# Hybrid block: chunked delta-rule recurrence, forgetting attention, gated merge, MLP

A Trainium2 kernel in Tile, and a series of changes to it. Each change is traced through the code, then its result is given.

The kernel splits fp32 operands into high and low F32R parts and forms most large products from three matmul passes, with results in 512-column PSUM tiles. Projections, a recurrence over nine 64-column chunks per pair of heads, and forgetting attention are written as Python generators; `Turns` picks the next one using time estimates from `Clock`, and that fixes the order in which instructions are written. Tile then tracks reads and writes of every tile, inserts all waits, and hands out the slots of each tag. The recurrence inverts triangular 64-by-64 blocks and carries a state from chunk to chunk, while `forget` turns gate logits into a cumulative sum in `fF_d`. The tail merges both branches through gates and runs an MLP whose second product uses seven block products.

## The inputs

The reference program's inputs, by name, type and shape:

~~~text
x: float32 [1, 512, 1024]
meta: float32 [16, 1024]
norm_mix: float32 [1, 1024]
w_in: float32 [1, 1024, 5384]
b_gate: float32 [1, 2048]
b_f: float32 [1, 8]
tm_mu: float32 [1, 1792]
w0: float32 [1, 512]
w_lora_up: float32 [1, 64, 512]
a0: float32 [1, 512]
a_lora_up: float32 [1, 64, 512]
g_lora_up: float32 [1, 128, 512]
k_k: float32 [1, 512]
k_a: float32 [1, 512]
r_k: float32 [1, 8, 64]
lnx_g: float32 [1, 512]
lnx_b: float32 [1, 512]
q_gain: float32 [1, 64]
k_gain: float32 [1, 64]
w_out_rw: float32 [1, 512, 1024]
w_out_fx: float32 [1, 512, 1024]
w_o: float32 [1, 1024, 1024]
norm_mlp: float32 [1, 1024]
w_up: float32 [1, 1024, 4096]
w_down: float32 [1, 4096, 1024]
~~~

## The kernel

This version passes the check below. Parts that the changes do not touch are left out, as marked.

~~~python
import bisect
import math
from contextlib import ExitStack, nullcontext
import concourse.bass as bass
import concourse.tile as tile
from concourse import mybir
from concourse._compat import with_exitstack
F32 = mybir.dt.float32
F32R = mybir.dt.float32r
BF16 = mybir.dt.bfloat16
I32 = mybir.dt.int32
AF = mybir.ActivationFunctionType
ALU = mybir.AluOpType
AX = mybir.AxisListType
PSUM = bass.MemoryType.PSUM
DRAM = bass.MemoryType.DRAM
T = 528
NM = 16
S = 512
TP = 576
PADT = TP - T
NCH = 9
HT = T // 2
KB = 8
CDEC = math.exp(-0.5)
SLICES = (4, 4, 4, 4)
FIRST = (0, 4, 8, 12)
SLOTS = ("L0", "L1", "bkT", "Bm")
C_MU = 0
C_W0 = 14
C_A0 = 18
C_KK = 22
C_KA = 26
C_RK = 30
C_LG = 34
C_LB = 38
C_QG = 42
C_KG = 43
C_BG = 44
C_BF = 60
C_GN = 61
C_FL = 69
N_PAR = C_FL + 64
B_LORA = 0
B_GD = 1
B_PAIR = 2
B_GATE = 2 + 24
def bc(ap, dim, n):
    shape = list(ap.shape)
    shape.insert(dim, n)
    return ap.unsqueeze(dim).to_broadcast(shape)
class Clock:
    SLACK = 0.15
    HOP = 0.15
    RATE = {"DVE": (0.18, 1.06e-3), "Activation": (0.25, 0.85e-3), "Pool": (0.30, 2.1e-3)}
    def __init__(self, nc):
        self.nc = nc
        self.seen = len(nc.cur_bb.bb.instructions)
        self.pe = 0.0
        self.form = None
        self.urgent = False
        self.spans, self.w, self.r, self.free, self.rings = {}, {}, {}, {}, {}
    def last(self, name):
        return max(self.w.get(name, 0.0), self.r.get(name, 0.0))
    def ring(self, tag, n, bufs):
        ring = self.rings.get(tag, [])
        return max([self.last(ring[j]) for j in range(len(ring) - bufs, len(ring) - bufs + n) if 0 <= j < len(ring)] + [0.0])
    def ready(self, *aps):
        return max([self.w.get(a.tensor.name, 0.0) for a in aps] + [0.0])
    def book(self, eng, at, cost):
        sp = self.spans.setdefault(eng, [])
        for j in range(max(bisect.bisect_left(sp, (at, at)) - 1, 0), len(sp)):
            if sp[j][0] - at >= cost or (self.urgent and sp[j][0] > at):
                break
            at = max(at, sp[j][1])
        bisect.insort(sp, (at, at + cost))
        return at
    def read(self):
        new = self.nc.cur_bb.bb.instructions[self.seen:]
        self.seen += len(new)
        for x in new:
# ... lines 82 to 92 left out
            out = outs[0].tensor.name
            eng = "Pool" if out.startswith("wlo") else str(x.engine).split(".")[-1]
            def cols(a):
                return math.prod(n for _, n in a.ap[1:])
            deps = max([self.w.get(n, 0.0) for n in names] + [self.free.get(out, 0.0)])
            if eng == "PE":
                n = cols(outs[0])
                rows, width = x.tile_size
                if ins[0].dtype == F32R:
                    cost = n / 2400 + 0.013
                else:
# ... lines 104 to 108 left out
            else:
                size = max([cols(a) for a in outs + (ins if "Reduce" in str(x.opcode) else [])])
                if eng in self.RATE and "DMA" not in str(x.opcode):
                    fixed, per = self.RATE[eng]
                    end = self.book(eng, max(deps, self.last(out)), fixed + per * size) + fixed + per * size
                else:
                    cost = 0.3 + size * 128 * 4 / 2.0e5
                    end = self.book("DMA", max(deps, self.last(out)), cost) + cost + 2.0
            for o in outs:
                self.w[o.tensor.name] = max(self.w.get(o.tensor.name, 0.0), end + self.HOP)
            for n in names:
                self.r[n] = max(self.r.get(n, 0.0), end + self.HOP)
class Event:
    done = False
class Turns:
    ROOM = {0: 0.0, 1: 0.8, 2: 1.5, 3: 1.5, 4: 2.5, 8: 0.5}
    def __init__(self, tc, clock):
        self.tc, self.clock, self.streams, self.count = tc, clock, [], 0
    def add(self, rank, stream):
        self.count += 1
        self.streams.append([rank, self.count, stream, None])
        self.streams.sort(key=lambda s: s[:2])
# ... lines 131 to 151 left out
def kernel_body(ctx, tc, ht, x, win, par, cst, gain, lora, wout, wo, wup, wdn, out, dbg=None):
# ... lines 153 to 156 left out
    V, G, A = nc.vector, nc.gpsimd, nc.scalar
    def dump(name, ap):
        if name in dbg:
            nc.sync.dma_start(dbg[name], ap)
    cp = ctx.enter_context(tc.tile_pool(name="cp", bufs=1))
    wp = ctx.enter_context(tc.tile_pool(name="wp", bufs=2))
    dr = ctx.enter_context(tc.tile_pool(name="dr", bufs=1, space=DRAM))
    cs = cp.tile([128, 544], F32, name="cs")
    pr = cp.tile([128, N_PAR], F32, name="pr")
    ident, ones_blk, tmask, cmask = (cs[:, 128 * i:128 * i + 128] for i in range(4))
    mask16 = cs[:, 512:]
    pr1 = cp.tile([128, 14], F32, name="pr1")
    prh = cp.tile([128, 4, 4], F32, name="prh")
    qg8 = cp.tile([128, 1], F32, name="qg8")
    eps = cp.tile([128, 1], F32, name="eps")
    even = cp.tile([128, 2], F32, name="even")
    smask = cp.tile([128, NCH, 64], BF16, name="smask")
    def rsqrt(x, pool, tag, shape, iters=3):
        y = pool.tile(shape, F32, name=tag + "y", tag=tag + "y")
        w = pool.tile(shape, F32, name=tag + "w", tag=tag + "w")
# ... lines 177 to 187 left out
    def load_h(src, low, tag, bufs):
        raw = wp.tile([128, 512], F32, name=tag + "raw", bufs=bufs[0])
        asked.append(nc.sync.dma_start(raw, src))
        hi = wp.tile([128, 512], F32R, name=tag + "hi", bufs=bufs[1])
        lo = wp.tile([128, 512], F32R, name=tag + "lo", bufs=bufs[2])
        casts.append((A.copy(hi, raw), low.tensor_tensor(lo, raw, hi.bitcast(F32), ALU.subtract)))
        return hi, lo
    def load_w(src, low=(V, V)):
        return [load_h(src[:, 512 * j:512 * j + 512], low[j], "w", (4, 4, 4)) for j in range(2)]
    def wk(w, k):
        return [x[:, 128 * (k % 4):128 * (k % 4) + 128] for x in w[k // 4]]
    def after(ins, prev):
        tc.add_manual_dep(ins.ins, prev.ins.name, mybir.DependencyInfo(mybir.DependencyClass.NoSync, mybir.DependencyReason.DATA),
                          reason="one accumulation at a time")
    table = {"tanh": [], "pin": None}
    def tanh(*args, **kw):
        x = act(*args, func=AF.Tanh, **kw)
        table["tanh"].append(x)
        return x
    def pinned(prev):
        if table["tanh"] or table["pin"] is None:
            p = nc.scalar.preload_act_table_set("natural_log_exp_and_others")
            after(p, prev)
            for x in table["tanh"]:
                after(p, x)
            table["tanh"], table["pin"] = [], p
        return table["pin"]
    def split(hi, lo, x):
        return A.copy(hi, x), V.tensor_tensor(lo, x, hi.bitcast(F32), ALU.subtract)
    def passes(w, x):
        return ((w[0], x[0]), (w[0], x[1]), (w[1], x[0]))
    yp = ctx.enter_context(tc.tile_pool(name="yp", bufs=1))
    kp = ctx.enter_context(tc.tile_pool(name="kp", bufs=1))
    ps = ctx.enter_context(tc.tile_pool(name="ps", bufs=2, space=PSUM))
    gates_d = [dr.tile([128, S], F32, name=f"gd{i}") for i in range(16)]
    ys = {}
    quarters = [[wdn[i][256 * c:256 * c + 256] for c in range(8)] for i in range(4)]
    with ExitStack() as st:
        up = st.enter_context(tc.tile_pool(name="up", bufs=1))
        def ppj(tag):
            return ps.tile([128, 512], F32, name="pj", tag=tag, bufs=2 if tag == "pj" else 1)
        def psm(name="psm"):
            return ps.tile([128, 512], F32, name=name, tag="sm", bufs=4)
        uhi, ulo = (up.tile([128, KB, TP], F32R, name=name)[:, :, PADT:] for name in ("uhi", "ulo"))
        U = (uhi, ulo)
        SEQ = ((NM, T),)
        rp = st.enter_context(tc.tile_pool(name="rp", bufs=1))
        def tshift(blk, dst, tag="tm"):
            tm = rp.tile([128, 1 + T], F32, name="tm", tag=tag)
            V.memset(tm[:, 0:1], 0.0)
            def evac(po, sl):
                act(tm[:, sl.start + 1:sl.stop + 1], po, AF.Copy, scale=pr[:, C_MU + blk:C_MU + blk + 1])
                return V.scalar_tensor_tensor(dst[:, sl], po, pr1[:, blk:blk + 1], tm[:, sl], ALU.mult, ALU.add)
            return evac
        V.memset(eps, 1e-6)
        tiny = rp.tile([128, 1], F32, name="tiny")
        primed, last = {}, {}
        ck = Clock(nc)
        nc.scalar.preload_act_table_set("natural_log_exp_and_others")
        lhi = up.tile([128, 2, T], F32R, name="lhi")
        llo = up.tile([128, 2, T], F32R, name="llo")
        fF = kp.tile([8, T], F32, name="fF", tag="Bm", bufs=2)
        fF_d = dr.tile([8, T], F32, name="fF_d")
        f0 = kp.tile([8, T], F32, name="f0", tag="L0", bufs=2)
        f1 = kp.tile([8, T], F32, name="f1", tag="L1", bufs=2)
        lfs = [rp.tile([128, TP], F32, name=f"lf{i}", tag=("okk", "orr")[i]) for i in range(2)]
        lf, gf = (x[:, :T] for x in lfs)
        with tc.tile_pool(name="xp", bufs=2) as xp:
            ones = xp.tile([128, 128], F32, name="ones", bufs=1)
            V.memset(ones, 1.0)
            xt = [yp.tile([128, KB, HT], F32, name=f"xt{t}", tag=("y_rw", "y_fx")[t]) for t in range(2)]
            nc.sync.dma_start(pr, par)
            for c in range(4):
                nc.sync.dma_start(xt[0][:, 2 * c:2 * c + 2, :].rearrange("p a b -> p (a b)"), ht[0, c])
            raws = []
            for blk in (B_LORA, B_GD, B_PAIR + 3):
# ... lines 264 to 266 left out
                for j in range(2):
                    raw = wp.tile([128, 512], F32, name="wraw", bufs=4)
# ... lines 269 to 271 left out
            ohi, olo = ([xp.tile([128, 512], F32R, name=f"{name}{i}", bufs=1) for i in range(4)] for name in ("ohi", "olo"))
            primed[B_PAIR + 3] = [[wp.tile([128, 512], F32R, name=name, bufs=4) for name in ("whi", "wlo")] for j in range(2)]
# ... lines 274 to 276 left out
            wf = xp.tile([128, KB, 32], F32, name="wf", bufs=1)
            pick = xp.tile([128, 8], F32, name="pick", bufs=1)
# ... lines 279 to 281 left out
            part = [xp.tile([128, HT], F32, name=f"part{i}", bufs=1) for i in range(3)]
            rss = [xp.tile([128, HT], F32, name="rs", bufs=2) for t in range(2)]
            sqs = {}
            def high(i):
                A.copy(ohi[i], raws[i])
            def rest(i):
                V.tensor_tensor(olo[i], raws[i], ohi[i].bitcast(F32), ALU.subtract)
            def square(t, c):
                sqs[t, c] = sq = xp.tile([128, 2, HT], F32, name="sq", bufs=4)
                act(sq, xt[t][:, chunks[c], :], AF.Square)
            def group(po, c, k, a, b):
                g = 2 * (c % 2) + k
                mm(po[32 * g:32 * g + 32], a, b, start=c < 2, stop=c > 1)
            def gate(t, c):
                for k in range(2):
                    group(col[t][1], c, k, wf[:, 2 * c + k, :], xt[t][:, 2 * c + k, :])
            def root(t):
                act(rss[t], col[t][0], AF.Ln, bias=eps, scale=1.0 / 1024 / (1, 32)[t])
                act(rss[t], rss[t], AF.Exp, scale=-0.5)
            def scaled(t, c):
                for k in range(2 * c, 2 * c + 2):
                    V.scalar_tensor_tensor(xt[t][:, k, :], xt[t][:, k, :], pr[:, C_GN + k:C_GN + k + 1], rss[t], ALU.mult, ALU.mult)
            def upper(t, c):
                return A.copy(uhi[:, chunks[c], tks[t]], xt[t][:, chunks[c], :])
            def lower(t, c):
                return V.tensor_tensor(ulo[:, chunks[c], tks[t]], xt[t][:, chunks[c], :], uhi[:, chunks[c], tks[t]].bitcast(F32), ALU.subtract)
            def products(t, c):
                for q, po in enumerate(pos[t]):
                    for k in range(2 * c, 2 * c + 2):
                        i = 2 * q + k // 4
                        for n, (a, b) in enumerate(passes((ohi[i], olo[i]), U)):
                            mm(po, a[:, 128 * (k % 4):128 * (k % 4) + 128], b[:, k, tks[t]], start=k + n == 0, stop=k == 7 and n == 2)
            ET = mybir.EngineType
# ... lines 315 to 397 left out
        y_rw = yp.tile([128, 4, S], F32, name="y_rw")
        y_fx = yp.tile([128, 4, S], F32, name="y_fx")
# ... lines 400 to 412 left out
        fp = st.enter_context(tc.tile_pool(name="fp", bufs=1))
        Tt = rp.tile([128, NCH, 2, 64], F32, name="Tt")
# ... lines 415 to 418 left out
        def banks(n):
            return ck.ring("sm", n, 4)
        chains, lent = [0], []
        def block_bank():
            free = [(ck.ring("pj", 1, 2), 0, "pj")]
            if not chains[0]:
                free += [(ck.ring(tag, 1, 1), 1, tag) for tag in ("ch", "py")]
            return min(free)
        jobs = []
        count = [0]
        def ask(rank, blk, begin, parts=((0, HT), (HT, T)), need=None):
            ev = Event()
            jobs.append((rank, count[0], blk, begin, parts, ev, need))
            jobs.sort(key=lambda j: j[:2])
            count[0] += 1
            return ev
        def fetch(job):
# ... lines 436 to 438 left out
            for j in range(2):
                raw = wp.tile([128, 512], F32, name="wraw", bufs=4)
# ... lines 441 to 443 left out
        def convert(job, raws):
# ... lines 445 to 447 left out
            for raw in raws:
                hi = wp.tile([128, 512], F32R, name="whi", bufs=4)
                lo = wp.tile([128, 512], F32R, name="wlo", bufs=4)
# ... lines 451 to 488 left out
        def gate_job(i):
            def begin():
                def evac(po, sl):
                    gt = fp.tile([128, S], F32, name="gt")
                    act(gt, po, AF.Identity, bias=pr[:, C_BG + i:C_BG + i + 1])
                    A.dma_start(gates_d[i], gt)
                return evac
# ... lines 496 to 500 left out
        def two(j, k):
            ys[4 * j + k] = t = kp.tile([128, 2, S], F32R, name="ys", tag=SLOTS[(4 * j + k) // 2], bufs=2)
            return t[:, 0, :], t[:, 1, :]
# ... lines 504 to 511 left out
            for k in range(2, 4):
                split(*two(0, k), y_rw[:, k, :])
        forgot = Event()
        def forget():
            s_ = act(f0, f0, AF.Identity, bias=pr[:8, C_BF:C_BF + 1])
            V.scalar_tensor_tensor(f1, f0, -1.0, f0, ALU.mult, ALU.max)
            pin = pinned(s_)
            after(act(f1, f1, AF.Exp, scale=-1.0), pin)
            after(act(f1, f1, AF.Ln, bias=1.0), pin)
            V.scalar_tensor_tensor(f1, f0, 0.0, f1, ALU.min, ALU.subtract)
            V.memset(f0, 1.0)
            V.tensor_tensor_scan(fF, f0, f1, 0.0, ALU.mult, ALU.subtract)
            nc.sync.dma_start(fF_d, fF)
            forgot.done = True
        class Fox:
            WHOLE = ((0, HT), (HT, T))
            def __init__(self, p):
                self.b0 = B_PAIR + 6 * p
                self.q_done, self.k_done, self.v_done = (Event() for i in range(3))
            def ask_normed(self, i, parts, name, need):
                d = {}
                def begin():
                    c0 = parts[0][0]
                    d["f"] = f = fp.tile([128, T - c0], F32, name=name, bufs=2)
                    d["sq"] = sq = fp.tile([128, T], F32, name="fsq", tag="fsq", bufs=2)
                    def evac(po, sl):
                        d["s"] = act(sq[:, sl], po, AF.Square)
                        A.copy(f[:, sl.start - c0:sl.stop - c0], po)
                    return evac
                d["in"] = ask(2, self.b0 + i, begin, parts, need)
                return d
            def ask(self, need_q=None, need_k=None):
                self.dq = self.ask_normed(0, SEQ, "qa", need_q)
                self.dk = self.ask_normed(1, self.WHOLE, "ka", need_k)
            def ask_values(self):
                def begin():
                    self.v = fp.tile([128, T], F32, name="vf", tag="fsq", bufs=2)
                    return lambda po, sl: A.copy(self.v[:, sl], po)
                self.v_in = ask(2, self.b0 + 2, begin, need=self.q_done)
            def normed(self, d, parts, gcol):
                yield d["in"]
                f, sq = d["f"], d["sq"]
                yield lambda: max(ck.ready(sq), banks(len(parts)))
                pin = None
                for a0, a1 in parts:
                    pq = psm("pssq")[:, :a1 - a0]
                    mm(pq, ones_blk, sq[:, a0:a1], start=True, stop=True)
                    pin = pin or pinned(d["s"])
                    after(act(sq[:, a0:a1], pq, AF.Ln, bias=eps, scale=1.0 / 64), pin)
                c0 = parts[0][0]
                act(sq[:, c0:], sq[:, c0:], AF.Exp, scale=-0.5)
                V.scalar_tensor_tensor(f, f, gcol, sq[:, c0:], ALU.mult, ALU.mult)
                return f
        def fox_features():
            fox = [Fox(p) for p in range(4)]
            fox[0].ask()
            fox[0].ask_values()
            fox[1].ask(fox[0].k_done, fox[0].v_done)
            for p, x in enumerate(fox):
                if p > 1:
                    yield fox_near[p - 2]
                    x.ask(fox_done[p - 2])
                if p > 0:
                    x.ask_values()
                q = yield from x.normed(x.dq, SEQ, qg8)
                x.q_done.done = True
                k = yield from x.normed(x.dk, x.WHOLE, pr[:, C_KG:C_KG + 1])
                x.k_done.done = True
                yield x.v_in
                yield lambda: max(ck.ready(x.v), banks(2))
                vt = fp.tile([128, 4, 128], F32, name="vt", bufs=2)
                vm = fp.tile([48, 128], F32, name="vm", bufs=2)
                pv = psm("pv")
                for j in range(4):
                    nc.tensor.transpose(pv[:, 128 * j:128 * j + 128], x.v[:, NM + 128 * j:NM + 128 * j + 128], ident)
                A.copy(vt.rearrange("p a b -> p (a b)"), pv)
                pvm = psm("pvm")
                nc.tensor.transpose(pvm[:16, :128], x.v[:, :NM], ident)
                for e, hs in enumerate(hss):
                    A.copy(vm[32 * e:32 * e + 16, hs], pvm[:16, hs])
                x.v_done.done = True
                yield forgot
                fox_tiles[p] = q, k, vt, vm
                fox_ready[p].done = True
        def attention():
            pms = [fp.tile([128, 48], F32, name=f"pm{i}") for i in range(2)]
            for pm in pms:
                G.memset(pm, 0.0)
            for p in range(4):
# ... lines 601 to 603 left out
                pT = [fp.tile([128, 10, 128], F32, name=f"pT{e}") for e in range(2)]
                pTm = fp.tile([48, S], F32, name="pTm")
                for e in range(2):
                    nF = fp.tile([128, T], F32, name=f"nF{e}")
                    nc.sync.dma_start(nF, fF_d[2 * p + e:2 * p + e + 1, :].to_broadcast([128, T]))
                    along.append(nF)
                def scored(i):
# ... lines 611 to 620 left out
                    for e in range(2):
                        pe = fp.tile([128, T if i % 2 else T - 128], F32, name=f"pe{i % 2}", bufs=2)
                        nm = fp.tile([128, 2], F32, name="nm", bufs=3)
# ... lines 624 to 629 left out
                        rsum = fp.tile([128, 1], F32, name="rsum", bufs=3)
# ... lines 631 to 683 left out
        def v9(t):
            return t.rearrange("p (a b) -> p a b", b=64)
        def pad(t):
            G.memset(t[:, :PADT], 0.0)
            return t[:, PADT:]
        lora_line = [(0, 0), (1, 0), (2, 0), (0, 1), (1, 1), (3, 0), (2, 1), (3, 1)]
        lora_raws = {}
        def fetch_lora():
            if lora_line:
                p, part = lora_line.pop(0)
                raw = rp.tile([128, 128], F32, name="lraw", bufs=2)
                nc.sync.dma_start(raw, lora[p][:, 128 * part:128 * part + 128])
                lora_raws[p, part] = raw
        fetch_lora()
        fetch_lora()
        def load_lora(p, part, bufs):
            raw = lora_raws.pop((p, part))
            lw = [wp.tile([128, 128], F32R, name=f"lw{part}{i}", bufs=bufs) for i in range(2)]
# ... lines 702 to 706 left out
        class Pair:
            def __init__(self, p):
                self.p, self.b0 = p, B_PAIR + 6 * p + 3
            def col(self, base):
                return pr[:, base + self.p:base + self.p + 1]
            def ask_block(self, name, i, bufs=1, need=None):
                def begin():
                    t = rp.tile([128, TP], F32, name=name, bufs=bufs)
                    setattr(self, name, t)
                    return tshift(3 * self.p + i, pad(t))
                return ask(1, self.b0 + i, begin, need=need)
            def ask_keys(self, need=None):
                self.k_in = self.ask_block("okk", 0, need=need)
                self.r_in = self.ask_block("orr", 1, need=need)
            def ask_values(self, need=None):
                self.v_in = self.ask_block("ov", 2, 2, need=need)
            def decay(self):
                p = self.p
                lw = load_lora(p, 0, 1)
                self.sg = sg = rp.tile([128, TP], F32, name="sg")
                self.tha = rp.tile([128, TP], F32, name="tha")
                dst = [pad(sg), pad(self.tha)]
                for a0, a1 in ((0, HT), (HT, T)):
                    yield lambda: max(ck.ready(lhi, llo, *lw), banks(2))
                    pos = [psm("pup")[:, :HT] for i in range(2)]
                    for n, (wi, xi) in enumerate(((0, 0), (0, 1), (1, 0))):
                        for po, hs in zip(pos, hss):
                            mm(po, lw[wi][hs], (lhi, llo)[xi][hs, 0, a0:a1], start=n == 0, stop=n == 2)
                    for i in range(2):
                        tanh(dst[i][:, a0:a1], pos[i], bias=prh[:, i, p:p + 1], scale=0.5)
                V.tensor_scalar(dst[0], dst[0], 0.5, 0.5, ALU.mult, ALU.add)
                self.lc = lc = rp.tile([128, TP], F32, name="lc")
                V.tensor_tensor_scan(lc, smask.rearrange("p a b -> p (a b)"), sg, 0.0, ALU.mult, ALU.add)
                self.P = P = rp.tile([128, NCH, 64], F32, name="P")
                act(P.rearrange("p a b -> p (a b)"), lc, AF.Exp, scale=-CDEC)
                act(lc, lc, AF.Exp, scale=CDEC)
                self.pend = rp.tile([128, NCH], F32, name="pend", bufs=4)
                V.tensor_copy(self.pend, P[:, :, 63])
            def keys(self):
                p = self.p
                okr, thr, kp, pinv = self.okk[:, PADT:], self.tha[:, PADT:], self.sg, v9(self.lc)
                self.sq = sq = rp.tile([128, TP], F32, name="sq")
# ... lines 749 to 756 left out
                act(sq[:, :T], sq[:, :T], AF.Exp, scale=-0.5)
                V.tensor_scalar(kp[:, PADT:], thr, prh[:, 2, p:p + 1], prh[:, 3, p:p + 1], ALU.mult, ALU.add)
                V.tensor_tensor(kp[:, PADT:], kp[:, PADT:], okr, ALU.mult)
                V.scalar_tensor_tensor(okr, okr, self.col(C_KK), sq[:, :T], ALU.mult, ALU.mult)
                kkn, kp3, tha3 = v9(self.okk), v9(kp), v9(self.tha)
                self.BK = BK = rp.tile([128, NCH, 2, 64], F32, name="BK", tag="BK")
                self.KT = KT = rp.tile([128, NCH, 2, 64], F32, name="KT", tag="KT")
# ... lines 764 to 767 left out
            def rows(self):
                kkn, r3, P = v9(self.okk), v9(self.orr), self.P
                self.L = l0, l1 = [kp.tile([128, NCH, 128], F32, name=f"L{e}", bufs=2) for e in range(2)]
                V.scalar_tensor_tensor(l0[:, :, 1:64], kkn[:, :, 1:64], -1.0, P[:, :, 0:63], ALU.mult, ALU.mult)
                V.tensor_scalar(l0[:, :, 0:1], kkn[:, :, 0:1], -1.0, None, ALU.mult)
                A.copy(l1[hss[1], :, :64], l0[hss[1], :, :64])
                V.tensor_tensor(l0[:, :, 64:128], r3, P, ALU.mult)
                A.copy(l1[hss[1], :, 64:], l0[hss[1], :, 64:])
                G.tensor_tensor(self.sq[:, :S], self.orr[:, 64:], self.sg[:, 64:], ALU.mult)
            def bonus(self):
                rkb = rp.tile([128, 128], F32, name="rkb", tag="yT")
                after(V.tensor_scalar(rkb, ones_blk, self.col(C_RK), None, ALU.mult), last["DVE"])
                yield lambda: max(ck.ready(rkb, self.sq), banks(1))
                bp = psm("pbn")
                mm(bp, rkb, self.sq[:, :S], start=True, stop=True)
                self.bv = bv = rp.tile([128, S], F32, name="bv", bufs=2)
                V.tensor_tensor(bv, bp, self.ov[:, 64:], ALU.mult)
                act(bv, bv, AF.Identity, bias=self.col(C_LB))
            def scores(self):
                BK, L, KT = self.BK, self.L, self.KT
                self.bkT = bkT = kp.tile([128, NCH, 128], F32, name="bkT", bufs=2)
                self.Bm = Bm = kp.tile([128, NCH, 128], F32, name="Bm", bufs=2)
                for c0 in range(0, NCH, 3):
                    yield lambda: max(ck.ready(BK, *L) if c0 == 0 else 0.0, banks(2))
                    sb, sk = [psm("psr").rearrange("p (a b) -> p a b", b=128) for e in range(2)]
                    for j in range(3):
                        for sp, row, turn in ((sb, 0, 1), (sk, 1, -1)):
                            for (e, hs), os in zip(enumerate(hss), hss[::turn]):
                                mm(sp[os, j, :], BK[hs, c0 + j, row, :], L[e][hs, c0 + j, :], start=True, stop=True)
                    V.tensor_tensor(Bm[:, c0:c0 + 3, :], sb[:, :3, :], bc(tmask, 1, 3), ALU.mult)
                    for e, os in enumerate(hss[::-1]):
                        V.tensor_tensor(L[e][os, c0:c0 + 3, :], sk[os, :3, :], bc(tmask[os], 1, 3), ALU.mult)
                    yield lambda: max(ck.ready(KT), banks(1))
                    pb = psm("pbt").rearrange("p (a b) -> p a b", b=128)
                    for c in range(c0, c0 + 3):
                        nc.tensor.transpose(pb[:, c - c0, :], KT[:, c, :, :].rearrange("p a b -> p (a b)"), ident)
                    A.copy(bkT[:, c0:c0 + 3, :64], pb[:, :3, :64])
                    for hs, os in zip(hss, hss[::-1]):
                        A.copy(bkT[hs, c0:c0 + 3, 64:], pb[os, :3, 64:])
        def inverse(g, Bms, late):
            n2 = 2 * NCH
            Ain = rp.tile([128, 32, 32], F32, name="Ain", tag="Ain")
            G.memset(Ain[:, :, n2:], 0.0)
            AX_ = [rp.tile([128, 1152], F32, name=f"AX{i}", tag=("BK", "KT")[i]) for i in range(2)]
# ... lines 812 to 819 left out
            def blocks16(i):
                two = AX_[i][:, :1056].rearrange("p (b x) -> p b x", b=2)[:, :, :512]
                return two.rearrange("p b (t i) -> p b t i", i=32)[:, :, :16, :16]
            At2, X2 = blocks16(0), blocks16(1)
            tmp = rp.tile([128, 256], F32, name="tmp", tag="yT")
# ... lines 825 to 829 left out
            TT = rp.tile([128, 32, 32], F32, name="TT", tag="Ain")
# ... lines 831 to 836 left out
            LIVE = NCH - 1
            Dn, W2 = (AX_[i][:, :64 * LIVE].rearrange("p (a b) -> p a b", b=32) for i in (1, 0))
            V.tensor_copy(Dn, At[:, :, 2:n2].rearrange("p t n -> p n t"))
            qs = [slice(32 * q, 32 * q + 32) for q in range(4)]
            cells = [(2 * c + pr_ - 2, pr_, c) for c in range(1, NCH) for pr_ in range(2)]
            def half(q):
                return qs[q % 2]
            def bank(name):
                return psm(name).rearrange("p (a b) -> p a b", b=32)
            yield lambda: max(ck.ready(Dn), banks(1))
            p1 = bank("pw")
            for n, pr_, c in cells:
                for q in range(4):
                    mm(p1[qs[q], n, :], Bms[pr_][qs[q], c, half(q)], Dn[qs[q], n, :], start=True, stop=True)
            V.tensor_tensor(W2, p1, bc(mask16, 1, 2 * LIVE), ALU.mult)
            yield lambda: max(ck.ready(W2, Tt), banks(2))
            p1, p2 = bank("pw"), bank("pw")
            for n, pr_, c in cells:
                for e, hs in enumerate(hss):
                    mm(p1[hs, n, :], Tt[qs[2 * e], c, pr_, :], W2[qs[2 * e], n, :], start=True, stop=True)
            for n, pr_, c in cells:
                for q in range(4):
                    mm(p2[qs[q], n, :], W2[qs[q], n, :], Tt[qs[q], c, pr_, half(q)], start=True, stop=True)
            V.tensor_tensor(Dn, Dn, p1, ALU.add)
            T2 = Tc[:, 2:, :]
            for odd in range(2):
                to = T2[:, :, 32 * odd:32 * odd + 32]
                V.scalar_tensor_tensor(to, p2, even[:, odd:odd + 1], to, ALU.mult, ALU.add)
            W = rp.tile([128, 2 * LIVE, 32], F32, name="W", tag="orr")
            chains[0] += 1
            late()
            yield lambda: max(ck.ready(Dn, Tt), banks(1))
            p1 = bank("pw")
            for n, pr_, c in cells:
                for q in (0, 2):
                    mm(p1[qs[q + 1], n, :], Bms[pr_][qs[q], c, 32:64], Dn[qs[q], n, :], start=True, stop=True)
            for q in (1, 3):
                A.copy(W[qs[q]], p1[qs[q]])
            yield lambda: max(ck.ready(W), banks(1))
            p1 = bank("pw2")
# ... lines 877 to 881 left out
        def chain(g, prs):
# ... lines 883 to 885 left out
            def turned(c):
# ... lines 887 to 894 left out
                for hv in hss[:n // 64]:
                    if made[0] % 3 < 2:
                        uv = rp.tile([128, 2, 2, 2, 64], F32, name="uv", bufs=2)
# ... lines 898 to 903 left out
            def out(c):
                return py[:, 128 * (c % 2):128 * (c % 2) + 128].rearrange("p (a b) -> p a b", b=64)
            def finish(c, uv):
                po = out(c)
                for pr_ in range(2):
# ... lines 909 to 914 left out
            py = ps.tile([128, 512], F32, name="py", tag="py", bufs=1)
# ... lines 916 to 918 left out
            for c in range(NCH):
                yield lambda: max(ck.ready(uv), ck.ring("ch", 1, 1) if c == 0 else 0.0)
                ch = ps.tile([128, 512], F32, name="pch", tag="ch", bufs=1)[:, :384].rearrange("p (a b c) -> p a b c", b=2, c=64)
# ... lines 922 to 924 left out
                Rs = rp.tile([128, 2, 64], F32, name="Rs")
                V.tensor_copy(Rs, ch[:, 0])
                yield lambda: ck.ready(Rs)
                for pr_ in range(2):
                    for hs in hss:
                        mm(ch[hs, 1, pr_, :], Tt[hs, c, pr_, :], Rs[hs, pr_], start=True, stop=True)
                for e, hs in enumerate(hss):
                    V.tensor_copy(uv[hs, 0, e], ch[hs, 1])
                if c > 1:
                    finish(c - 1, old)
                if c < NCH - 1:
                    if c % 2:
                        yield lambda: banks(1)
                        uvs = turned(c + 1)
                        nxt = next(uvs)
                    else:
                        nxt = kept
                    SP = rp.tile([128, 2, 64], F32, name="SP")
                    for e, hs in enumerate(hss):
                        for pr_ in range(2):
                            act(SP[hs, pr_], uv[hs, 1, e, pr_], AF.Copy, scale=prs[pr_].pend[hs, c:c + 1])
                    if c % 2:
                        kept = next(uvs, None)
                yield lambda: max(ck.ready(uv), ck.last(py.tensor.name))
                if c < NCH - 1:
                    for pr_ in range(2):
                        for e, hs in enumerate(hss):
                            mm(ch[hs, 2, pr_, :], prs[pr_].bkT[:, c, 64 * e:64 * e + 64], uv[:, 0, e, pr_, :], start=True, stop=True)
                    for e, hs in enumerate(hss):
                        V.tensor_tensor(nxt[hs, 1, e], ch[hs, 2], SP[hs], ALU.add)
                if c > 0:
                    for pr_ in range(2):
                        for e, hs in enumerate(hss):
                            mm(out(c)[hs, pr_, :], prs[pr_].L[e][:, c, 64:128], uv[:, 1, e, pr_, :], start=pr_ == 0, stop=False)
                if c < NCH - 1:
                    uv, old = nxt, uv
            finish(NCH - 1, uv)
            chained[g].done = True
            chains[0] -= 1
        def group_norm(g, y, c0, prs, lws):
            st1 = rp.tile([128, 2, 4], F32, name="st1")
# ... lines 966 to 968 left out
            ysq = rp.tile([128, 2, 4, 64], F32, name="ysq", tag="Ain")
            act(ysq, y, AF.Square)
            st2 = rp.tile([128, 2, 4], F32, name="st2")
# ... lines 972 to 984 left out
            for pr_ in range(2):
                p = 2 * g + pr_
                yT = rp.tile([128, 4, 64], F32, name="yT", bufs=1)
# ... lines 988 to 997 left out
        def recurrent():
# ... lines 999 to 1002 left out
            for g in range(2):
                prs = pairs[2 * g:2 * g + 2]
                for j, q in enumerate(prs):
# ... lines 1006 to 1011 left out
                    yield q.r_in
                    if j == 0 and g > 0:
                        yield chained[0]
                    q.rows()
                    done.done = True
                    yield from q.scores()
                    if g == 0 and j == 0:
                        forget()
                    if j == 0:
                        yield from prs[1].decay()
                    if j == 0 and g > 0:
                        yield values_read[0]
                    yield q.v_in
                    if j == 0 and g > 0:
                        yield normalised[0][1]
                    yield from q.bonus()
                yield from inverse(g, [q.Bm for q in prs], (lambda: pairs[2].ask_keys(inverted[0])) if g == 0 else lambda: None)
                inverted[g].done = True
                turns.add(0, chain(g, prs))
                if g == 0:
# ... lines 1032 to 1045 left out
    hp = ctx.enter_context(tc.tile_pool(name="hp", bufs=1))
    hres = hp.tile([128, 4, 1024], F32, name="hres")
    wide = [0]
    def ppo():
        return ps.tile([128, 512], F32, name="po", tag="sm", bufs=4)
    def ppd():
        tag = ("pj", "pj", "ch", "py")[wide[0] % 4]
        wide[0] += 1
        return ps.tile([128, 512], F32, name="pd", tag=tag, bufs=2 if tag == "pj" else 1)
    with ExitStack() as st:
        mp = st.enter_context(tc.tile_pool(name="mp", bufs=1))
        ahead = [load_w(wout[0])]
        mhi = mp.tile([128, KB, S], F32R, name="mhi")
        mlo = mp.tile([128, KB, S], F32R, name="mlo")
        table["pin"] = None
        for m in range(KB):
            w = ahead.pop() if ahead else load_w(wout[m])
            pp = []
            for br in range(2):
                g = mp.tile([128, S], F32, name=f"gl{br}", bufs=2)
# ... lines 1066 to 1078 left out
        M = (mhi, mlo)
        wohi = mp.tile([128, KB, 512], F32R, name="wohi")
        wolo = mp.tile([128, KB, 512], F32R, name="wolo")
        gB = mp.tile([128, 1024], F32, name="gB2")
# ... lines 1083 to 1085 left out
        raws = [hp.tile([128, KB, S], F32, name=name + "raw", tag=name) for name in ("zhi", "zlo")]
        pin = pinned(merged)
        early = []
        for j in range(2):
            we = yp.tile([128, 2, 2, 512], F32R, name=f"we{j}", tag=("y_rw", "y_fx")[j])
# ... lines 1091 to 1107 left out
        zhi = hp.tile([128, KB, S], F32R, name="zhi", tag="zhi")
        zlo = hp.tile([128, KB, S], F32R, name="zlo", tag="zlo")
        ssb = mp.tile([128, 4], F32, name="ssb")
        for i in range(4):
            hr = hres[:, i, :512]
            V.tensor_tensor(hr, hr, pd[i], ALU.add)
            xt = mp.tile([128, 1024], F32, name="xt2", bufs=2)
# ... lines 1115 to 1126 left out
        for i in range(4):
# ... lines 1128 to 1135 left out
            xt = mp.tile([128, 1024], F32, name="xt2", bufs=2)
            ss = mp.tile([128, 1], F32, name="ss2", bufs=2)
# ... lines 1138 to 1149 left out
    Z = (zhi, zlo)
    with ExitStack() as st:
        dp = st.enter_context(tc.tile_pool(name="dp", bufs=1))
        def up_part(w, po, t0, t1):
            n = 0
            for k in range(KB):
                for a, b in passes(wk(w, k), Z):
                    mm(po[:, t0:t1], a, b[:, k, t0:t1], start=n == 0, stop=n == 23)
                    n += 1
        def up_evac(po, out, by_act):
            r = dp.tile([128, 512], F32, name="r", bufs=2)
# ... lines 1161 to 1167 left out
            def halves(a, b):
                A.copy(fhi[:, j, a:b], R[:, a:b])
                V.tensor_tensor(flo[:, j, a:b], R[:, a:b], fhi[:, j, a:b].bitcast(F32), ALU.subtract)
# ... lines 1171 to 1178 left out
        FACTORS = (A11, B11), (A12, B21), (A22, T4), (S2, T2), (S3, T3), (S1, T1), (S4, B22)
        AHEAD = 2
# ... lines 1181 to 1183 left out
        def quarter(right, pair, pool=dp, name="traw", bufs=3, queue=nc.sync):
            raw = pool.tile([128, 512], F32, name=name, bufs=bufs)
            d = queue.dma_start(raw, quarters[right][pair // 2][128 * (pair % 2):128 * (pair % 2) + 128])
            if name == "traw" and queue is nc.sync:
                after(d, asked[-1])
            return raw
        def factor_sums(p0, j):
# ... lines 1191 to 1193 left out
            pieces = [kp.tile([128, 2, 512], F32, name=f"t{j}", tag=SLOTS[j], bufs=2) for _ in range(2)]
# ... lines 1195 to 1198 left out
        def right_factor(right, pair):
            return sums[right, pair] if (right, pair) in sums else quarter(right, pair, wp, "wraw", 4)
        def fill(n):
            while line and len(ready) < n:
                right, p, j = line.pop(0)
                raw = right_factor(right, p + j)
                hi = wp.tile([128, 512], F32R, name="whi", bufs=4)
                lo = wp.tile([128, 512], F32R, name="wlo", bufs=4)
# ... lines 1207 to 1209 left out
        v1, v5 = (dp.tile([128, 2, 512], F32, name=name) for name in ("v1", "v5"))
        x6, x7 = ([ppd() for i in range(2)] for _ in range(2))
        WHOLE, HALVES = slice(0, 512), (slice(0, 256), slice(256, 512))
        def parts(x):
            return [(0, WHOLE)] + ([(1, WHOLE)] if len(x) == 2 else [(1, cols) for cols in HALVES])
        later = []
        def soon(*jobs):
            later.extend(jobs)
        for p0, n_pairs in zip(FIRST, SLICES):
            fhi = dp.tile([128, max(SLICES), 7, 256], F32R, name="fhi")
            flo = dp.tile([128, max(SLICES), 7, 256], F32R, name="flo")
# ... lines 1221 to 1227 left out
            for n, b_ in enumerate(blocks):
# ... lines 1229 to 1237 left out
                if n % 2 == 0:
                    R = yp.tile([128, 8, 256], F32, name="R", tag=("y_rw", "y_fx")[n // 2 % 2])
# ... lines 1240 to 1244 left out
            first, last = p0 == 0, p0 + n_pairs == 16
            def product(x, left, start, stop, end=False):
                for j in range(n_pairs):
                    fill(1)
# ... lines 1249 to 1258 left out
                    for i, k, u in order:
                        rows, cols = parts(x)[i]
                        for n, (a, c) in enumerate(passes((fhi, flo), u)):
                            mm(x[i][:, cols], a[:, k, left, 128 * rows:128 * rows + 128], c[:, cols], start=start and k == 0 and n == 0,
                               stop=stop and k == n_pairs - 1 and n == 2)
            def own(left, end=False):
                x = [ppo() for i in range(2 + end)]
                product(x, left, True, True, end)
                return x
            def gathered(v, left):
                for i, x in enumerate(own(left)):
                    if first:
                        A.copy(v[:, i], x)
                    else:
                        V.tensor_tensor(v[:, i], v[:, i], x, ALU.add)
            def add(a, b, i, x, op, cols=WHOLE):
                h = hr[a][b][:, i, cols]
                V.tensor_tensor(h, h, x[:, cols], op)
            def store(a, b, i, cols=WHOLE, queue=nc.sync):
                r0 = 256 * a + 128 * i
                queue.dma_start(out[r0:r0 + 128, 512 * b:512 * b + 512][:, cols], hr[a][b][:, i, cols])
            def added(a, b, left, op, end=False):
                xs = own(left, end)
                for n, (x, (i, cols)) in enumerate(zip(xs, parts(xs))):
                    add(a, b, i, x, op, cols)
                    if end:
                        store(a, b, i, cols, nc.scalar if n == 1 else nc.sync)
# ... lines 1286 to 1313 left out
    def blocks(w):
        n = w.shape[1] // 128
        return w.reshape(8, 128, n, 128).transpose(2, 1, 0, 3).reshape(n, 128, 1024)
# ... lines 1317 to 1360 left out
def kernel(**inputs):
# ... lines 1362 to 1367 left out
    for name, a in packed.items():
        a = np.ascontiguousarray(a)
        arrays[f"in_{name}"] = a
        args.append(nc.dram_tensor(f"in_{name}", a.shape, mybir.dt.from_np(a.dtype), kind="ExternalInput").ap())
    out = nc.dram_tensor("out_0", (S, 1024), F32, kind="ExternalOutput").ap()
# ... lines 1373 to 1377 left out
~~~

## The check

Each version is built for the chip and then run in the instruction-level simulator with its race detector on. The run must end, and the outputs must be finite and agree with the reference within bounds. A version can fail by a data race (a PSUM bank conflict among them), a semaphore race, a deadlock, NaN or inf, wrong values, a read of memory that it has not written, or a refusal by the build. The simulator fills memory that was never written with NaN and refuses most reads of bytes that still belong to an earlier tile. Tile gives a tile its slot at its first write; tiles of one tag take their slots in the order in which the code first writes them, while other ready work may be reordered; a deadlock over slots is found when the kernel is built.

## Change 1, to the kernel above

This one passes the check and is taken as given; a later change starts from it.

~~~diff
--- before.py
+++ after.py
@@ -110,6 +110,8 @@
                 size = max([cols(a) for a in outs + (ins if "Reduce" in str(x.opcode) else [])])
                 if eng in self.RATE and "DMA" not in str(x.opcode):
                     fixed, per = self.RATE[eng]
+                    if eng == "DVE" and (getattr(x, "is_tensor_tensor_scan", False) or any(a.ap[-1][0] > 4 for a in outs + (ins[:1] if "Transpose" in str(x.opcode) else []))):
+                        per *= 2
                     end = self.book(eng, max(deps, self.last(out)), fixed + per * size) + fixed + per * size
                 else:
                     cost = 0.3 + size * 128 * 4 / 2.0e5
@@ -512,15 +514,18 @@
             for k in range(2, 4):
                 split(*two(0, k), y_rw[:, k, :])
         forgot = Event()
-        def forget():
-            s_ = act(f0, f0, AF.Identity, bias=pr[:8, C_BF:C_BF + 1])
-            V.scalar_tensor_tensor(f1, f0, -1.0, f0, ALU.mult, ALU.max)
-            pin = pinned(s_)
-            after(act(f1, f1, AF.Exp, scale=-1.0), pin)
-            after(act(f1, f1, AF.Ln, bias=1.0), pin)
-            V.scalar_tensor_tensor(f1, f0, 0.0, f1, ALU.min, ALU.subtract)
-            V.memset(f0, 1.0)
-            V.tensor_tensor_scan(fF, f0, f1, 0.0, ALU.mult, ALU.subtract)
+        forgets = [fp.tile([8, T], F32, name=f"forget{i}", tag=tag) for i, tag in enumerate(("nF0", "nF1", "pT0"))]
+        def biased():
+            return act(forgets[0], f0, AF.Identity, bias=pr[:8, C_BF:C_BF + 1])
+        def forget(prev):
+            fa, fb, fF = forgets
+            V.scalar_tensor_tensor(fb, fa, -1.0, fa, ALU.mult, ALU.max)
+            pin = pinned(prev)
+            after(act(fb, fb, AF.Exp, scale=-1.0), pin)
+            after(act(fb, fb, AF.Ln, bias=1.0), pin)
+            V.scalar_tensor_tensor(fb, fa, 0.0, fb, ALU.min, ALU.subtract)
+            G.memset(fa, 1.0)
+            V.tensor_tensor_scan(fF, fa, fb, 0.0, ALU.mult, ALU.subtract)
             nc.sync.dma_start(fF_d, fF)
             forgot.done = True
         class Fox:
@@ -559,7 +564,7 @@
                     pin = pin or pinned(d["s"])
                     after(act(sq[:, a0:a1], pq, AF.Ln, bias=eps, scale=1.0 / 64), pin)
                 c0 = parts[0][0]
-                act(sq[:, c0:], sq[:, c0:], AF.Exp, scale=-0.5)
+                d["s"] = act(sq[:, c0:], sq[:, c0:], AF.Exp, scale=-0.5)
                 V.scalar_tensor_tensor(f, f, gcol, sq[:, c0:], ALU.mult, ALU.mult)
                 return f
         def fox_features():
@@ -577,6 +582,8 @@
                 x.q_done.done = True
                 k = yield from x.normed(x.dk, x.WHOLE, pr[:, C_KG:C_KG + 1])
                 x.k_done.done = True
+                if p == 0:
+                    forget(x.dk["s"])
                 yield x.v_in
                 yield lambda: max(ck.ready(x.v), banks(2))
                 vt = fp.tile([128, 4, 128], F32, name="vt", bufs=2)
@@ -774,9 +781,10 @@
                 V.tensor_tensor(l0[:, :, 64:128], r3, P, ALU.mult)
                 A.copy(l1[hss[1], :, 64:], l0[hss[1], :, 64:])
                 G.tensor_tensor(self.sq[:, :S], self.orr[:, 64:], self.sg[:, 64:], ALU.mult)
+                self.rkb = rp.tile([128, 128], F32, name="rkb")
+                after(V.tensor_scalar(self.rkb, ones_blk, self.col(C_RK), None, ALU.mult), last["DVE"])
             def bonus(self):
-                rkb = rp.tile([128, 128], F32, name="rkb", tag="yT")
-                after(V.tensor_scalar(rkb, ones_blk, self.col(C_RK), None, ALU.mult), last["DVE"])
+                rkb = self.rkb
                 yield lambda: max(ck.ready(rkb, self.sq), banks(1))
                 bp = psm("pbn")
                 mm(bp, rkb, self.sq[:, :S], start=True, stop=True)
@@ -1016,7 +1024,7 @@
                     done.done = True
                     yield from q.scores()
                     if g == 0 and j == 0:
-                        forget()
+                        biased()
                     if j == 0:
                         yield from prs[1].decay()
                     if j == 0 and g > 0:
~~~

## Change 2, on top of change 1

This one passes the check and is taken as given; a later change starts from it.

~~~diff
--- before.py
+++ after.py
@@ -248,10 +248,8 @@
         nc.scalar.preload_act_table_set("natural_log_exp_and_others")
         lhi = up.tile([128, 2, T], F32R, name="lhi")
         llo = up.tile([128, 2, T], F32R, name="llo")
-        fF = kp.tile([8, T], F32, name="fF", tag="Bm", bufs=2)
         fF_d = dr.tile([8, T], F32, name="fF_d")
         f0 = kp.tile([8, T], F32, name="f0", tag="L0", bufs=2)
-        f1 = kp.tile([8, T], F32, name="f1", tag="L1", bufs=2)
         lfs = [rp.tile([128, TP], F32, name=f"lf{i}", tag=("okk", "orr")[i]) for i in range(2)]
         lf, gf = (x[:, :T] for x in lfs)
         with tc.tile_pool(name="xp", bufs=2) as xp:
~~~

## Change 3, to the kernel above

~~~diff
--- before.py
+++ after.py
@@ -943,9 +943,7 @@
                     for e, hs in enumerate(hss):
                         for pr_ in range(2):
                             act(SP[hs, pr_], uv[hs, 1, e, pr_], AF.Copy, scale=prs[pr_].pend[hs, c:c + 1])
-                    if c % 2:
-                        kept = next(uvs, None)
-                yield lambda: max(ck.ready(uv), ck.last(py.tensor.name))
+                yield lambda: max(ck.ready(uv), ck.ring("py", 1, 1))
                 if c < NCH - 1:
                     for pr_ in range(2):
                         for e, hs in enumerate(hss):
~~~

The change removes the `kept = next(uvs, None)` step taken for odd `c` in `chain`, and makes the following wait use `ck.ring("py", 1, 1)` in place of `ck.last(py.tensor.name)`. Two things are to be checked: whether `kept` names the filled `uv` tile for chunk `c + 1` at each even `c`, and whether the matmuls into `py` remain ordered after the reads of its earlier contents.

At odd `c`, `uvs = turned(c + 1)` is a generator whose loop `for hv in hss[:n // 64]` yields one `uv` tile per 64 rows. `nxt = next(uvs)` takes the tile for chunk `c + 1`; the deleted line took the one for `c + 2`, which the following even `c` picks up by `nxt = kept`. At `c` = 0, `kept` serves chunk 1. With the line gone, `c` = 2, 4 and 6 pass that same tile on as chunks 3, 5 and 7.

The printed lines of `chain` write only `uv[hs, 0, e]` and `nxt[hs, 1, e]`, 64 partitions for each `e`. The matmuls with `prs[pr_].bkT[:, c, ...]` and `prs[pr_].L[e][:, c, 64:128]` read all 128, so the other 64 are chunk 1's rows. They are written and finite, so nothing is refused. From chunk 3 on, the sum stored in `nxt[hs, 1, e]` carries the error into every later chunk.

The new lambda for `py` only returns a time estimated by `Clock`; Tile's tracking of `py` orders its matmuls behind earlier reads. That place holds, and the output is numerically wrong.

Verdict: it gives wrong values.

Result: the version gave wrong values.

~~~text
output 0 (1, 512, 1024): relative error 8.209e-01 (under 2e-2 is asked for); farthest at (0, 415, 282): -453.00653076171875 for 874.4733276367188
~~~

## Change 4, to the kernel above

~~~diff
--- before.py
+++ after.py
@@ -852,8 +852,8 @@
             yield lambda: max(ck.ready(W2, Tt), banks(2))
             p1, p2 = bank("pw"), bank("pw")
             for n, pr_, c in cells:
-                for e, hs in enumerate(hss):
-                    mm(p1[hs, n, :], Tt[qs[2 * e], c, pr_, :], W2[qs[2 * e], n, :], start=True, stop=True)
+                for q in range(4):
+                    mm(p1[qs[q], n, :], Tt[qs[q], c, pr_, half(q)], W2[qs[q], n, :], start=True, stop=True)
             for n, pr_, c in cells:
                 for q in range(4):
                     mm(p2[qs[q], n, :], W2[qs[q], n, :], Tt[qs[q], c, pr_, half(q)], start=True, stop=True)
~~~

The change replaces the two matmuls per cell that fill `p1` from `Tt[qs[2 * e], c, pr_, :]` with four matmuls, one per quadrant, on `Tt[qs[q], c, pr_, half(q)]` and `W2[qs[q]]`. Two things are to be checked: whether quadrants 1 and 3 of `p1` receive the product that `Dn` must add there, and whether later reads of `Dn` agree with those rows' contents.

`half(0)` and `half(2)` are columns 0 to 31, so quadrants 0 and 2 of `p1` keep the operands they had: `Tt[qs[q], c, pr_, half(q)]` transposed times `W2[qs[q], n, :]`. Quadrants 1 and 3 took the other column half of the even quadrant's `Tt`; now they take their own diagonal block and their own `W2`. The matmul into `p2[qs[q], n, :]` uses the same two operands swapped, so `p1` is now the transpose of `p2` in all four quadrants. `Dn` and `Tt` gain the same correction, one transposed.

`cells` has 16 entries, so 64 matmuls fill 128 rows by 512 columns and `V.tensor_tensor(Dn, Dn, p1, ALU.add)` reads only written elements. Each matmul has `start=True, stop=True`; the Trainium skill's page "PSUM — Partial Sum Buffer" says the first matmul clears bits, not data, so neighbouring blocks survive. Row tile `q` writes only quadrant `q`, so no two row tiles meet there. The printed read that follows takes `Dn[qs[q], n, :]` for `q in (0, 2)`, whose values are unchanged. In the kernel above, quadrants 1 and 3 of `Dn` did not receive the correction that `Tt` received there, and that kernel passes, so no later step takes them as inverses.

Verdict: it passes the check.

Result: the version passed the check.

## Change 5, on top of change 2

~~~diff
--- before.py
+++ after.py
@@ -1021,8 +1021,6 @@
                     q.rows()
                     done.done = True
                     yield from q.scores()
-                    if g == 0 and j == 0:
-                        biased()
                     if j == 0:
                         yield from prs[1].decay()
                     if j == 0 and g > 0:
~~~

The change removes the call of `biased()` that `recurrent` makes after the first pair's scores, leaving the function defined and the call of `forget` in `fox_features` unchanged. Two things are to be checked: whether `forgets[0]` holds the biased values of `f0` when `forget` reads it, and whether the slot of `f0` under tag `L0` is released for the pairs' `L0` tiles.

In `forget`, `fa` is `forgets[0]`. Its first instruction, `V.scalar_tensor_tensor(fb, fa, -1.0, fa, ALU.mult, ALU.max)`, reads `fa` twice, a later one reads it again, and only then does `G.memset(fa, 1.0)` write it. The values had come from `act(forgets[0], f0, AF.Identity, ...)` inside `biased`, which is no longer called. The first access to `forgets[0]` is now a read.

The pool `fp` is entered after the `with` block of `xp` has ended, so at that read the bytes under `forgets[0]` are what earlier tiles left there. The check refuses most reads of bytes that still belong to an earlier tile, a vector instruction's among them, and the run stops at this vector instruction. A chip would be harmed as well: the cumulative sum sent to `fF_d` would be built from stale data.

`f0` holds one of the two slots of `L0`. Removing a reader takes one condition away from its release and adds none, so the pairs' `l0` tiles wait for nothing new. The slots are in order; the unwritten read ends the run.

Verdict: it reads memory that it has not written, or goes out of bounds.

Result: the version read memory that it had not written, or went out of bounds.

~~~text
RuntimeError: Attempt to read data for sbuf tensor forget0_431 (id: 63) accessed memory that's potentially conflicting with
  - ones_116 (line 256, id: 22)
  - ohi0_142 (line 272, id: 31)
~~~
